# A change to a kernel

A Trainium2 kernel in raw Bass. Each change is traced through the code before it is run; then its result is given, and at the end why.

## The inputs

From the reference program:

~~~python
D_MODEL = 1024
BATCH = 1
SEQ = 256
DEPTH = 2
CHUNK = 64
EPS = 1e-6
GMLP_BLOCK = 128
A_HEADS = 4
A_WIDTH = D_MODEL // 2
A_HEAD_DIM = A_WIDTH // A_HEADS
POOL_WINDOWS = (2, 4, 8, 16)
B_GROUPS = len(POOL_WINDOWS)
B_WIDTH = D_MODEL // 2
B_GROUP_DIM = B_WIDTH // B_GROUPS
AB_IN_WIDTH = 2 * A_WIDTH + B_WIDTH
AB_OUT_WIDTH = A_WIDTH + B_WIDTH
RWKV_HEAD_DIM = 64
RWKV_HEADS = D_MODEL // RWKV_HEAD_DIM
DECAY_RANK = max(32, round(1.8 * D_MODEL ** 0.5 / 32) * 32)
AAA_RANK = max(32, round(1.8 * D_MODEL ** 0.5 / 32) * 32)
MV_RANK = max(32, round(1.3 * D_MODEL ** 0.5 / 32) * 32)
GATE_RANK = max(32, round(0.6 * D_MODEL ** 0.8 / 32) * 32)
GN_EPS = 64e-5
FFN_HIDDEN = ((8 * D_MODEL // 3 + 255) // 256) * 256
N_EVEN = (DEPTH + 1) // 2
N_ODD = DEPTH // 2
DEPTH_2 = 1
CONV_DIM = 1024
CONV_KERNEL = 31
N_HEADS = 8
QK_NOPE_DIM = 128
QK_ROPE_DIM = 64
V_HEAD_DIM = 128
Q_LORA_RANK = 384
KV_LORA_RANK = 256
ROPE_THETA = 10000.0
Q_BLOCK = 128
N_BRANCHES = 2
def setup_inputs(seed=0):
    out = dict(first_inputs(seed))
    for name, value in second_inputs(seed + 1).items():
        if name != "x":
            out[name + "_2"] = value
    return out
def setup_inputs(seed=0):
    import zlib
    import numpy as np
    out = dict(_drawn_inputs(seed))
    spreads = {}
    factors = {'ffn_norm': 2.889,
     'final_norm': 2.98,
     'sgu_gain': 6.13,
     'rwkv_w1': 8.0,
     'rwkv_w2': 8.0,
     'rwkv_a0': 3.2,
     'rwkv_a1': 3.386,
     'rwkv_a2': 3.439,
     'rwkv_k_k': 3.658,
     'rwkv_ln_w': 3.125,
     'rwkv_ln_b': 6.662,
     'b_ada_2': 3.875,
     'g_pre_mix_2': 7.677,
     'g_post_mix_2': 28.172,
     'g_pre_mlp_2': 24.687,
     'g_post_mlp_2': 30.048,
     'conv_b_2': 64.0,
     'conv_norm_g_2': 44.976,
     'conv_norm_b_2': 200.0,
     'q_norm_g_2': 8.0,
     'kv_norm_g_2': 8.0}
    for name, (base, spread) in spreads.items():
        noise = np.random.default_rng([zlib.crc32(name.encode()), seed]).standard_normal(out[name].shape)
        drawn = base * np.exp(spread * noise) if base else spread * noise
        out[name] = __import__('jax').numpy.asarray(drawn.astype(out[name].dtype))
    for name, factor in factors.items():
        out[name] = (out[name] * factor).astype(out[name].dtype)
    return out
~~~

## The kernel

This version passes the check below. Parts that the changes do not touch are left out, as marked.

~~~python
from contextlib import ExitStack
import numpy as np
import concourse.bass as bass
from concourse import mybir
F32 = mybir.dt.float32
F32R = mybir.dt.float32r
I32 = mybir.dt.int32
ACT = mybir.ActivationFunctionType
ALU = mybir.AluOpType
AX_X = mybir.AxisListType.X
P = 128
D = 1024
SEQ = 256
NT = SEQ // P
KT = D // P
EPS = 1e-6
GN_EPS = 64e-5
FFN = 2816
FC = 256
NFFN = FFN // FC
# ... lines 21 to 27 left out
RANK = 64
GRANK = 160
NH = 8
NOPE, ROPE, VD = 128, 64, 128
QL, KL = 384, 256
# ... lines 33 to 85 left out
SHARED = {
    "ff_act": (("ffn0.act", 22), ("ffn1.act", 22), ("mlp.act", 16)),
    "ff_mT": (("ffn0.mT", 11), ("ffn1.mT", 11), ("mlp.mT", 16)),
    "ff_h": (("ffn0.h", 11), ("ffn1.h", 11), ("mlp.h", 16)),
    "ff_gh": (("ffn0.gh", 11), ("ffn1.gh", 11), ("mlp.gh", 16)),
# ... lines 91 to 96 stand in the diff
    "pe_2": (("conv_T", 1), ("wst_T", 1), ("rw.T", 4)),
    "pe_3": (("mix0.T", 4), ("ffn1.T", 4)),
    "pe_4": (("spatial", 2), ("mod_T", 2)),
    "pe_5": (("pooled_T", 2), ("pre.T", 4)),
    "pe_6": (("yb_T", 2), ("gates_T", 1)),
    "pe_7": (("ya_T", 2), ("u_T", 4)),
    "pe_8": (("ffn0.T", 4), ("lq.T", 3)),
    "pe_9": (("mix1.T", 4), ("ro_T", 3)),
    "pe_10": (("rank_T", 2), ("at.s", 8)),
    "pe_11": (("logit", 8), ("at.T", 8)),
# ... lines 107 to 109 left out
    "pe_14": (("wkv.T", 4), ("cmean", 1)),
    "pe_15": (("wkv.gram", 8), ("cvar", 1)),
    "pe_16": (("wkv.gram_ts", 4), ("ym.T", 4)),
    "pe_17": (("wkv.x2", 4), ("pre2.T", 4)),
    "act_1": (("mix0.sq", 1), ("wkv.t4c", 4), ("gn_sq", 4), ("pre2.std", 2)),
    "act_2": (("mix0.std", 1), ("wkv.t8a", 4), ("gn_std", 4), ("pre2.xh", 4)),
    "act_3": (("mix0.xh", 8), ("wkv.r2a", 4), ("rw.xh", 4), ("post2.sq", 4)),
# ... lines 117 to 119 left out
    "act_7": (("zb_ready", 2), ("wkv.done", 4), ("fin.sq", 2)),
# ... lines 121 to 125 left out
    "act_13": (("c_act", 1), ("rw_mu", 1), ("glu.half", 1), ("glu_s", 8)),
# ... lines 127 to 132 left out
    "act_20": (("rkv.xh", 6), ("vt", 4)),
    "act_21": (("rkv", 12), ("at.pT", 8)),
# ... lines 135 to 196 left out
def B(name):
    return BASE.get(name, 0)
# ... lines 199 to 254 left out
def build(nc, A, masks_d, pool_d, out):
    plan = make_plan()
    ctx = ExitStack()
    with ctx:
# ... lines 259 to 261 left out
        def S(name):
            name = HOME.get(name, name)
            if name not in sems:
                sems[name] = ctx.enter_context(nc.semaphore(name.replace(".", "_")))
            return sems[name]
# ... lines 267 to 288 left out
        def W3(i, a, off=0, n=2048):
            return W(i, off, n).rearrange("p (a b) -> p a b", a=a)
# ... lines 291 to 300 left out
        def col(name, i=0):
            return cols[:, ROWS[name] + i:ROWS[name] + i + 1]
# ... lines 303 to 326 left out
        rank_wa = W3(6, KT, 0, 1024), W3(6, KT, 1024, 1024)
        rank_g = W3(8, KT, 0, KT * GRANK), W3(7, KT, 0, KT * GRANK)
# ... lines 329 to 349 left out
        def sources(name):
# ... lines 351 to 353 left out
            if what == "glu":
                v = flat.rearrange("p (a n) -> p a n", a=4)
                n0 = name[1] * 256
                return [(kblock(w_in, n0, 256, name[2]), v[:, :, 0:256]),
                        (kblock(w_in, D + n0, 256, name[2]), v[:, :, 256:512])]
            if what == "lat":
                n0, n = (LAT0, QL) if name[1] == 0 else (LAT0 + QL, KL + ROPE)
# ... lines 361 to 372 left out
        def _(sp):
# ... lines 374 to 390 left out
            def in_pieces(name, g):
                s, use, _, _ = plan.at[name]
                sp.wait_ge(w_used[s], use)
                for a, step in enumerate(("wkv.gkv", "wkv.x4", "wkv.t2", "wkv.t4")):
                    sp.wait_ge(S(step), B(step) + g + 1)
                    r0, n0 = name[2] * 512 + a * P, name[1] * 512
# ... lines 397 to 424 left out
            def rank_loads():
# ... lines 426 to 435 left out
                sp.dma_start(W(9, D, D), A["rwkv_k_a"][0].partition_broadcast(P)).then_inc(S("rw_vec"), 16)
                sp.dma_start(side[:, :], A["rwkv_r_k"][0].rearrange("h c -> (h c)").partition_broadcast(P)).then_inc(S("rw_vec"), 16)
            def load_ffn(l):
                uses, _ = plan.at[f"ffn{l}"]
                gate, up, down = A["ffn_w_gate"][l], A["ffn_w_up"][l], A["ffn_w_down"][l]
                def load_gu(c):
                    n0 = c * FC if isinstance(c, int) else sp.snap(c * FC)
# ... lines 443 to 462 left out
            def load_mlp():
                uses, _ = plan.at["mlp"]
                up, down = A["w_mlp_in_2"][0], A["w_mlp_out_2"][0]
                def load_up(s, c, use):
                    n0 = c * FC if isinstance(c, int) else sp.snap(c * FC)
                    sp.wait_ge(lo_ready[s], uses[s] + use)
                    sp.dma_start(raw[:, s, :].rearrange("p (a n) -> p a n", a=KT),
                                 up[:, bass.ds(n0, FC)].rearrange("(a p) n -> p a n", p=P)).then_inc(raw_loaded[s], 16)
# ... lines 471 to 477 left out
                with sp.Fori(0, NMLP // 2 - 1) as i:
# ... lines 479 to 484 left out
            sp.dma_start(h[:, :, :], A["x"][0].rearrange("(t p) n -> p t n", p=P)).then_inc(S("x_loaded"), 16)
            for name in plan.order[0:3]:
                load_block(name)
            sp.dma_start(W3(4, 4, 0, 512), A["sgu_w_s"][0].rearrange("h i j -> i h j")).then_inc(S("sgu_w"), 16)
            sp.dma_start(W(6, 256, D)[0:CK, :], A["conv_w_2"][0]).then_inc(S("conv_rows"), 16)
            sp.dma_start(W3(4, 4, 1024, 512), A["pool_w"][0].rearrange("g c d -> c g d")).then_inc(S("mixw"), 16)
            sp.dma_start(W(4, 1536, 512), A["sgu_gain"][0].partition_broadcast(P)).then_inc(S("mixw"), 16)
            sp.dma_start(W(3, 0, 12 * P), pool_d).then_inc(S("mixw"), 16)
            sp.dma_start(ccol, A["c_2"][0].rearrange("(p k) -> p k", k=KT)).then_inc(S("c_loaded"), 16)
            sp.dma_start(posi[:, :], A["positions_2"][0].rearrange("(t p) -> p t", p=P), allow_slow_non_contiguous=True).then_inc(S("pos"), 16)
# ... lines 495 to 506 left out
        ada_src = A["w_ada_2"][0].rearrange("(p k) n -> p k n", k=KT)
        NADA = 6 * D // 256
        ada_raw = [W3(w, KT) for w in (7, 9, 3, 4)]
        ada_acc = wide[:, 0:6 * D]
        @block.gpsimd
        def _(pool):
            nc.gpsimd.memset(ones[:, :], 1.0).then_inc(S("ones"), 1)
            pool.wait_ge(S("ones"), B("ones") + 1)
            nc.gpsimd.memset(lowr[64:65, 0:2 * SEQ], 1.0).then_inc(S("lowr_one"), 1)
            pool.wait_ge(S("wst"), B("wst") + 1)
            pool.wait_ge(S("lowr_one"), B("lowr_one") + 1)
# ... lines 518 to 524 stand in the diff
            pool.wait_ge(S("scaled"), B("scaled") + 16)
            pool.wait_ge(S("rkv"), B("rkv") + 12)
            def by_head(ap):
                return ap.rearrange("p (h c) -> p h c", c=HD)
            for hh in range(2):
                o, n0 = slice(512 * hh, 512 * hh + 512), B("fold") + 8 * hh
# ... lines 531 to 535 left out
                for t in range(NT):
                    bt = BTERM(W, side, gh_plain, gl_plain, hh, t)
                    pool.wait_ge(S("fold"), n0 + 1 + t)
                    nc.gpsimd.tensor_tensor(bt, bt, LN(wh_plain)[:, D + 512 * hh:D + 512 * hh + 512], ALU.add).then_inc(S("fold"), 1)
                pool.wait_ge(S("gate_out"), B("gate_out") + 2 * (hh + 1))
                for t in range(NT):
                    bt = BTERM(W, side, gh_plain, gl_plain, hh, t)
                    pool.wait_ge(S("fold"), n0 + 3 + t)
                    nc.gpsimd.tensor_tensor(bt, bt, GATE(xl_plain, hh, t), ALU.mult).then_inc(S("fold"), 1)
                for t in range(NT):
# ... lines 546 to 555 stand in the diff
        @block.tensor
        def _(pe):
            def mm3(o, lh, ll, rh, rl, start, stop):
# ... lines 559 to 594 left out
            def raw_transposes(name, kps):
                for kp in kps:
# ... lines 597 to 600 left out
                    m.then_inc(S(name + ".T"), 1)
            def norm_transposes(name):
                for t in range(NT):
                    pe.wait_ge(S(name + ".hn"), B(name + ".hn") + t + 1)
                    for kt in range(KT):
                        m = pe.transpose(ps[:, 4 + kt // 2, (kt % 2) * SEQ + t * P:(kt % 2) * SEQ + (t + 1) * P],
                                         hn[:, t, kt * P:(kt + 1) * P], ident)
                        if t == NT - 1 and kt % 2:
                            m.then_inc(S(name + ".T"), 1)
            def tile_transposes(name, t):
                for k in range(2):
# ... lines 612 to 614 left out
                    m.then_inc(S(name + ".T"), 1)
# ... lines 616 to 636 left out
            def ffn_loop(l, added):
# ... lines 638 to 644 left out
                def body(i, first, before_last=False):
                    if not first:
                        pe.wait_ge(S(f + ".h"), B(f + ".h") + i + 1)
                    gu_half(0, i + 1, 4)
                    pe.wait_ge(S(f + ".h"), B(f + ".h") + i + 1)
                    pe.wait_ge(S(f + ".h"), B(f + ".h") + 1)
                    hidden_transposes(f)
                    gu_half(1, i + 1, 4)
                    pe.wait_ge(S(f + ".gl"), B(f + ".gl") + i + 1)
                    pe.wait_ge(lo_ready[2], uses[2] + i + 1)
                    pe.wait_ge(lo_ready[2], uses[2] + 1)
                    down_part(2, 0, first)
                    if before_last:
                        pe.wait_ge(S(f + ".h"), B(f + ".h") + i + 2)
                        hidden_transposes(f)
                    down_part(2, 1, first).then_inc(w_used[2], 1)
# ... lines 661 to 676 left out
            def mlp_loop():
# ... lines 678 to 688 left out
                def body(c, s_next, use_next, before_last=False):
                    pe.wait_ge(S("mlp.act"), B("mlp.act") + c)
                    up(s_next, use_next, 0)
                    pe.wait_ge(S("mlp.h"), B("mlp.h") + c + 1)
                    pe.wait_ge(S("mlp.h"), B("mlp.h") + 1)
                    hidden_transposes("mlp")
                    up(s_next, use_next, 1)
                    pe.wait_ge(S("mlp.gl"), B("mlp.gl") + c + 1)
                    pe.wait_ge(lo_ready[2], uses[2] + c + 1)
                    pe.wait_ge(lo_ready[2], uses[2] + 1)
                    down_part(2, 0, False)
                    if before_last:
                        pe.wait_ge(S("mlp.h"), B("mlp.h") + c + 2)
                        hidden_transposes("mlp")
                    down_part(2, 1, False).then_inc(w_used[2], 1)
# ... lines 704 to 809 left out
            pe.wait_ge(S("rw_w1"), B("rw_w1") + 48)
            for part, x in enumerate((hT, xx)):
                for t in range(NT):
# ... lines 813 to 815 left out
                    else:
                        pe.wait_ge(S("mix1.xx"), B("mix1.xx") + t + 1)
                        pe.wait_ge(S("rw_mu"), B("rw_mu") + 1)
# ... lines 819 to 824 left out
            def turn_ranks():
                pe.wait_ge(S("rk"), B("rk") + 2)
                for t in range(NT):
                    turn(ps[0:RANK, 4, tok(t)], rk[:, t, 0:RANK])
                    turn(ps[0:RANK, 4, SEQ + t * P:SEQ + (t + 1) * P], rk[:, t, RANK:2 * RANK])
                    turn(ps[:, 5, tok(t)], rk[:, t, P:2 * P])
                    m = turn(ps[0:GRANK - P, 5, SEQ + t * P:SEQ + (t + 1) * P], rk[:, t, 2 * P:288])
                m.then_inc(S("rk_T"), 1)
            def logits(n):
                def products():
# ... lines 835 to 837 left out
                    for t in range(NT):
                        for c in range(2):
                            if n:
                                pe.wait_ge(S("sig"), B("sig") + 2 * t + c + 1)
                            pe.matmul(ps[:, 4 + 2 * t + c, :], lowr[0:RANK + 1, n * SEQ + t * P:n * SEQ + (t + 1) * P],
                                      W(4, n * D, D)[0:RANK + 1, c * 512:(c + 1) * 512], start=True, stop=True).then_inc(S("logit"), 1)
# ... lines 844 to 861 left out
            for n, what in enumerate("krv"):
                def rkv_free(c, n=n):
                    if n == 0:
                        pe.wait_ge(S("rk"), B("rk") + c + 1)
                    else:
                        pe.wait_ge(S("rkv"), B("rkv") + 4 * (n - 1) + 2 * c + 2)
                linear(what, "rkv.xl", 2, xcount=8 * n, free=rkv_free, after=between[n])
            rr, aa, vv = [W(w) for w in (0, 10, 6)]
# ... lines 870 to 876 stand in the diff
                half, slot = PLACE(name, p, e, q)
                if name == "xt":
                    name, slot = ("far", 2 * e + q - 2) if q >= 2 else ("xt0", slot)
# ... lines 880 to 887 left out
            def mul(g, b, l, r, at=0, w=CH):
                for p, e, q, half, to, j in units(l):
                    m = pe.matmul(bank(g, b + half)[to, at + j * w:at + (j + 1) * w], T(g, l, p, e, q), T(g, r, p, e, q, w),
                                  start=True, stop=True)
                return m
            def flip(g):
                if g >= 2:
                    pe.wait_ge(S("wkv.done"), B("wkv.done") + g - 1)
                    pe.wait_ge(S("wkv.st"), B("wkv.st") + g - 1)
                for q in range(4):
                    c = HEAD(g, HEADS(g, q))[0]
# ... lines 899 to 904 stand in the diff
            def gram(g):
                pe.wait_ge(S("wkv.ar"), B("wkv.ar") + g + 1)
                pe.wait_ge(S("wkv.bk"), B("wkv.bk") + g + 1)
# ... lines 908 to 941 left out
            def gram_v(g):
                pe.wait_ge(S("wkv.gk"), B("wkv.gk") + g + 1)
                for p, e, q, half, to, j in units("gk"):
                    v0 = HEAD(g, HEADS(g, q, e))[0]
                    m = pe.matmul(bank(g, 2 + half)[to, j * CH:(j + 1) * CH], T(g, "gk", p, e, q),
# ... lines 947 to 1345 left out
        def _(act):
# ... lines 1347 to 1351 left out
            def split_hi(s, use, loaded, width=SLOT):
# ... lines 1353 to 1357 left out
                act.activation(wh[:, s, 0:width], raw[:, s, 0:width], ACT.Copy).then_inc(hi_ready[s], 1)
# ... lines 1359 to 1366 left out
            def norm_std(name, ready, count):
                sqrt_table()
                act.wait_ge(S(ready), B(ready) + count)
                act.activation(hn[:, 1, :], h[:, 1, :], ACT.Square, scale=D ** -0.5, accum_out=nss[name][:, 1:2]).then_inc(S(name + ".sq"), 1)
# ... lines 1371 to 1376 left out
            def row_square(name, src, t, dst):
                act.activation(dst, src, ACT.Square, scale=D ** -0.5, accum_out=nss[name][:, t:t + 1]).then_inc(S(name + ".sq"), 1)
            def norm_hi(name, gain, base, dst=None, sem=".xh", kps=range(4)):
                for kp in kps:
                    act.wait_ge(S(name + ".T"), B(name + ".T") + kp + 1)
                    for j in range(2):
                        kt = 2 * kp + j
                        d = xh if dst is None else dst
                        act.activation(d[:, kt, :], ps[:, 4 + kp, j * SEQ:(j + 1) * SEQ], ACT.Identity,
                                       scale=col(gain, base + kt)).then_inc(S(name + sem), 1)
            def modulated(name, t, k, scale, shift, n):
                act.wait_ge(S(name + ".T"), B(name + ".T") + 2 * t + k + 1)
                for j in range(4):
                    kt = 4 * k + j
                    act.activation(hT_of[name][:, kt, t * P:(t + 1) * P], turned(name, t, k)[:, j, :], ACT.Identity,
                                   scale=scale[:, kt:kt + 1], bias=shift[:, kt:kt + 1]).then_inc(S(name + ".hA"), 1)
                act.wait_ge(S(name + ".hA"), B(name + ".hA") + 4 * n)
            def modulated_hi(name, t, k):
                o, tk = slice(4 * k, 4 * k + 4), slice(t * P, (t + 1) * P)
                act.activation(xh[:, o, tk], hT_of[name][:, o, tk], ACT.Copy).then_inc(S(name + ".xh"), 1)
            def split_in_place(name):
# ... lines 1398 to 1400 left out
                act.activation(wh[:, s, :], wl_plain[:, s * SLOT:(s + 1) * SLOT], ACT.Copy).then_inc(hi_ready[s], 1)
            def copy_hi(name, banks, kps=range(4)):
                for kp, b in enumerate(banks):
                    if kp not in kps:
                        continue
                    act.wait_ge(S(name + ".T"), B(name + ".T") + kp + 1)
                    act.activation(xh[:, 2 * kp:2 * kp + 2, :], ps[:, b, :].rearrange("p (a n) -> p a n", a=2), ACT.Copy)\
                       .then_inc(S(name + ".xh"), 1)
            def ffn_loop(f, uses, loads, per, fn, before_gh=None, after_gh=None, after_first=None):
                def gu(k, c):
                    split_hi(k, uses[k] + c, loads[k] + per[k] * c + per[k])
                def body(i, last):
                    if last:
                        split_hi(0, uses[0] + NFFN, loads[0] + per[0] * NFFN + per[2])
                    else:
                        gu(0, i + 1)
                    act.wait_ge(w_used[1], uses[1] + i + 1)
                    if not isinstance(i, int):
                        act.wait_ge(S(f + ".h"), B(f + ".h") + i)
                        act.wait_ge(S(f + ".h"), B(f + ".h") + 1)
                    elif i > 0:
                        act.wait_ge(S(f + ".h"), B(f + ".h") + i)
                    for t in range(NT):
                        act.activation(silu[:, t, :], ps[:, FFN_BANK(i) + t, 0:FC], fn, scale=nrs[f][:, t:t + 1]).then_inc(S(f + ".act"), 1)
                    if not last:
                        gu(1, i + 1)
                    elif before_gh:
                        before_gh()
                    act.wait_ge(S(f + ".mT"), B(f + ".mT") + i + 1)
                    if not last:
                        act.wait_ge(w_used[2], uses[2] + i)
                    act.wait_ge(S(f + ".mT"), B(f + ".mT") + 1)
                    act.activation((xh if last else gh)[:, 0:2, :], ps[:, 6, :].rearrange("p (a n) -> p a n", a=2), ACT.Copy).then_inc(S(f + ".gh"), 1)
                    if not last:
# ... lines 1435 to 1444 stand in the diff
                uses, loads = plan.at["mlp"]
                def up(s, use):
                    split_hi(s, uses[s] + use, loads[s] + 16 * use + 16)
                def body(c, s, use, more):
                    if isinstance(c, int) and c == 0:
                        split_hi(2, uses[2], loads[2] + 16)
                    act.wait_ge(w_used[s], uses[s] + use + 1)
                    if not (isinstance(c, int) and c == 0):
                        act.wait_ge(S("mlp.h"), B("mlp.h") + c)
                        act.wait_ge(S("mlp.h"), B("mlp.h") + 1)
                    act.activation(silu[:, :, :], ps[:, 4 + s, :].rearrange("p (t n) -> p t n", t=NT), ACT.Relu)\
                       .then_inc(S("mlp.act"), 1)
                    if more:
                        up(s, use + 1)
                    if isinstance(c, int) and c == NMLP - 1:
                        split_hi(0, uses[0] + NMLP // 2, loads[0] + 16 * (NMLP // 2) + 16)
                    elif not (isinstance(c, int) and c == 0):
                        split_hi(2, uses[2] + c, loads[2] + 16 * c + 16)
                    act.wait_ge(S("mlp.mT"), B("mlp.mT") + c + 1)
                    last = isinstance(c, int) and c == NMLP - 1
                    if not last:
                        act.wait_ge(w_used[2], uses[2] + c)
                    act.wait_ge(S("mlp.mT"), B("mlp.mT") + 1)
                    act.activation((xh if last else gh)[:, 0:2, :], ps[:, 6, :].rearrange("p (a n) -> p a n", a=2), ACT.Copy).then_inc(S("mlp.gh"), 1)
                body(0, 0, 0, True)
                with act.Fori(0, NMLP // 2 - 2) as i:
                    body(i * 2 + 1, 1, i, True)
                    body(i * 2 + 2, 0, i + 1, True)
                body(NMLP - 3, 1, NMLP // 2 - 2, True)
                body(NMLP - 2, 0, NMLP // 2 - 1, False)
                body(NMLP - 1, 1, NMLP // 2 - 1, False)
            act.dma_start(masks[:, 0:MHEAD], masks_d[:, 0:MHEAD]).then_inc(S("masks"), 16)
            act.dma_start(W(6, 0, P), A["vectors"][0:P, :]).then_inc(S("rows"), 16)
            act.dma_start(W(6, P, P)[0:CONVW - P, :], A["vectors"][P:CONVW, :]).then_inc(S("rows"), 16)
# ... lines 1479 to 1493 left out
            for t in range(NT):
                act.activation(za[:, t, 0:AW], ps[:, t, :], ACT.Gelu, scale=nrs["mix0"][:, t:t + 1]).then_inc(S("u_ready"), 1)
            split(("ab_in", 1, 1), ("ab_in", 2, 0), ("ab_in", 2, 1))
            used(act, ("ab_in", 1, 1))
            for t in range(NT):
                act.activation(za[:, t, AW:D], ps[:, 2 + t, :], ACT.Gelu, scale=nrs["mix0"][:, t:t + 1]).then_inc(S("v_ready"), 1)
# ... lines 1500 to 1502 left out
            for t in range(NT):
                act.activation(zb[:, t, :], ps[:, t, :], ACT.Copy, scale=nrs["mix0"][:, t:t + 1]).then_inc(S("zb_ready"), 1)
            split(("ab_out", 0, 0), ("ab_out", 0, 1))
            used(act, ("ab_in", 2, 1))
            for b in range(2):
                act.wait_ge(S("yb_T"), B("yb_T") + b + 1)
                for j in range(2):
                    kt = 2 * b + j
                    act.activation(xh[:, 4 + kt, :], ps[:, 4 + b, j * SEQ:(j + 1) * SEQ], ACT.Identity,
                                   scale=col("pool_scale", kt)).then_inc(S("ab.yh"), 1)
            for b in range(2):
                act.wait_ge(S("ya_T"), B("ya_T") + b + 1)
                act.activation(xh[:, 2 * b:2 * b + 2, :], ps[:, 6 + b, :].rearrange("p (a n) -> p a n", a=2), ACT.Copy)\
# ... lines 1516 to 1521 left out
            norm_hi("ffn0", "ffn_norm", 0, kps=(2, 3))
            norm_std("ffn0", "mix0.add", 4)
# ... lines 1524 to 1536 stand in the diff
            ffn_loop("ffn0", u_, l_, (32, 32, 16), ACT.Silu, lambda: split(("k", 0, 0)), first_k_block, ranks_by_mix)
            for t in range(NT):
                act.wait_ge(S("ffn0.add"), B("ffn0.add") + 2 * (t + 1))
# ... lines 1540 to 1542 left out
            for t, k in ((0, 1), (1, 0)):
                act.wait_ge(S("mix1.T"), B("mix1.T") + 2 * t + k + 1)
                for j in range(4):
                    kt = 4 * k + j
                    act.activation(hT_of["mix1"][:, kt, t * P:(t + 1) * P], turned("mix1", t, k)[:, j, :], ACT.Identity,
                                   scale=col("mix_norm", KT + kt)).then_inc(S("mix1.hA"), 1)
# ... lines 1549 to 1552 left out
            rkv = {"k": W3(5, NT), "r": W3(4, NT), "v": W3(6, NT)}
            mixes = {"k": W3(3, KT), "r": W3(2, KT), "v": W3(3, KT)}
            def mix_hi(n, what, k):
# ... lines 1556 to 1558 left out
                act.activation(xh[:, 4 * k:4 * k + 4, :], mixes[what][:, 4 * k:4 * k + 4, :], ACT.Copy).then_inc(S("rkv.xh"), 1)
            def take(n, what, c):
                used(act, (what, c, 1))
                for t in range(NT):
                    act.activation(rkv[what][:, t, c * 512:(c + 1) * 512], ps[:, 2 * c + t, :], ACT.Copy).then_inc(S("rkv"), 1)
# ... lines 1564 to 1570 left out
            for t in range(NT):
                act.wait_ge(S("rank_T"), B("rank_T") + t + 1)
                act.activation(rk[:, t, 0:P], ps[:, 2 * t, 0:P], ACT.Copy)
                act.activation(rk[:, t, P:288], ps[:, 2 * t + 1, 0:GRANK], ACT.Copy).then_inc(S("rk"), 1)
            act.wait_ge(S("rk_T"), B("rk_T") + 1)
            act.activation(lowr[0:RANK, 0:SEQ], ps[0:RANK, 4, 0:SEQ], ACT.Tanh).then_inc(S("rank"), 1)
            act.activation(lowr[0:RANK, SEQ:2 * SEQ], ps[0:RANK, 4, SEQ:2 * SEQ], ACT.Copy).then_inc(S("rank"), 1)
            act.activation(lowr[:, 2 * SEQ:3 * SEQ], ps[:, 5, 0:SEQ], ACT.Sigmoid)
            act.activation(lowr[0:GRANK - P, 3 * SEQ:4 * SEQ], ps[0:GRANK - P, 5, SEQ:2 * SEQ], ACT.Sigmoid).then_inc(S("rank"), 1)
# ... lines 1580 to 1603 left out
            act.wait_ge(S("rkv.xl"), B("rkv.xl") + 24)
            def decay_exps(n):
# ... lines 1606 to 1611 left out
                act.activation(W(buf, 512, 512), ps[:, 4 + n, :], ACT.Exp, scale=DECAY).then_inc(S("cum_read"), 1)
# ... lines 1613 to 1640 left out
            def out_of_pair(sem, dst, done, before=None):
                def step(g):
# ... lines 1643 to 1645 left out
                    act.activation(tmps[g % 2][dst].rearrange("p (x b n) -> p b x n", x=2, b=2),
                                   banks(g, 0).rearrange("p b (x n) -> p b x n", x=2), ACT.Copy).then_inc(S("wkv." + done), 1)
                return step
            def out_of_one(sem, b, dst, done, n):
                def step(g):
                    act.wait_ge(S("wkv." + sem), B("wkv." + sem) + g + 1)
                    act.activation(tmps[g % 2][dst][:, 0:n], bank(g, b)[:, 0:n], ACT.Copy).then_inc(S("wkv." + done), 1)
                return step
            def gkv_out(g):
                act.wait_ge(S("wkv.gkv"), B("wkv.gkv") + g + 1)
                act.activation(tmps[g % 2]["ga"].rearrange("p (b j x c) -> p b j x c", b=2, j=4, x=2)[:, :, :, 0, :],
                               banks(g, 2, 256).rearrange("p b (j c) -> p b j c", j=4), ACT.Copy).then_inc(S("wkv.gkvc"), 1)
            def h_out(g):
                act.wait_ge(S("wkv.q"), B("wkv.q") + g + 1)
                act.wait_ge(S("wkv.eh"), B("wkv.eh") + g + 1)
                act.activation(W3(0, NT)[:, g % 2, HALF(g)].rearrange("p (b i c) -> p b i c", b=2, i=4),
                               banks(g, 0).rearrange("p b (i c) -> p b i c", i=4)[:, :, :, 0:64], ACT.Copy).then_inc(S("wkv.hc"), 1)
            def e_out(g):
                act.wait_ge(S("wkv.qT"), B("wkv.qT") + g + 1)
                act.activation(E2(wide, g % 2, 4 * (g // 2), 4), bank(g, 0), ACT.Copy).then_inc(S("wkv.done"), 1)
            y = W3(0, NT)
            def gate_out(hh, t):
                act.wait_ge(S("gate_T"), B("gate_T") + 2 * hh + t + 1)
                act.activation(GATE(xl_plain, hh, t), ps[:, 2 + 4 * t, :], ACT.Copy).then_inc(S("gate_out"), 1)
# ... lines 1670 to 1722 left out
            copy_hi("rw", RW_BANKS, (0, 1))
            for t in range(NT):
                group_square(1, t)
# ... lines 1726 to 1731 stand in the diff
            norm_hi("ffn1", "ffn_norm", KT, kps=(0, 1))
            split_hi(1, u_[1], l_[1] + 32)
            norm_hi("ffn1", "ffn_norm", KT, kps=(2, 3))
            norm_std("ffn1", "mix1.add", 4)
            act.wait_ge(S("ffn1.rs"), B("ffn1.rs") + 1)
            act.dma_start(W(8, 0, D), A["final_norm"].partition_broadcast(P)).then_inc(S("fin_vec"), 16)
            act.dma_start(W(6, 0, D), A["g_post_mix_2"][0].partition_broadcast(P)).then_inc(S("post_vec"), 16)
            act.dma_start(W(6, D, D), A["g_post_mlp_2"][0].partition_broadcast(P)).then_inc(S("post_vec"), 16)
            def second_glu_block():
# ... lines 1741 to 1744 left out
                act.activation(wh[:, s, 0:1024], raw[:, s, 0:1024], ACT.Copy).then_inc(S("glu.half"), 1)
                act.activation(wh[:, s, 1024:SLOT], raw[:, s, 1024:SLOT], ACT.Copy).then_inc(hi_ready[s], 1)
            ffn_loop("ffn1", u_, l_, (32, 32, 16), ACT.Silu, lambda: split(("glu", 0, 0)), second_glu_block)
            for t in range(NT):
# ... lines 1749 to 1756 left out
                act.activation(nsd["pre"][:, t:t + 1], nsd["fin"][:, t:t + 1], ACT.Sqrt, scale=EPS, bias=nss["pre"][:, t:t + 1])\
# ... lines 1758 to 1773 left out
            def u_put(c):
                act.wait_ge(S("u_T"), B("u_T") + c + 1)
                act.activation(up_[:, 2 * c:2 * c + 2, CK - 1:CK - 1 + SEQ], ps[:, 4 + c, :].rearrange("p (a n) -> p a n", a=2),
                               ACT.Copy).then_inc(S("u_put"), 1)
# ... lines 1778 to 1788 left out
            for t in range(NT):
                act.activation(lat[:, t, 0:QL], ps[:, t, 0:QL], ACT.Copy).then_inc(S("lat"), 1)
# ... lines 1791 to 1793 left out
            for t in range(NT):
                act.activation(lat[:, t, QL:704], ps[:, 2 + t, 0:KL + ROPE], ACT.Copy).then_inc(S("lat"), 1)
# ... lines 1796 to 1801 left out
            for c in range(4):
# ... lines 1803 to 1809 left out
                else:
                    for kt in range(5):
                        act.wait_ge(S("lq.T"), B("lq.T") + kt // 2 + 1)
                        act.activation(xh[:, kt, :], ps[:, 4 + kt // 2, (kt % 2) * SEQ:(kt % 2 + 1) * SEQ], ACT.Identity,
                                       scale=col("q_norm_g_2", kt) if kt < 3 else col("kv_norm_g_2", kt - 3)).then_inc(S("lq.xh"), 1)
# ... lines 1815 to 1954 left out
        def _(v):
# ... lines 1956 to 1999 left out
            def modulated(name, t, k, scale, shift):
                v.wait_ge(S(name + ".T"), B(name + ".T") + 2 * t + k + 1)
                for j in range(4):
                    kt = 4 * k + j
                    v.tensor_scalar(hT_of[name][:, kt, t * P:(t + 1) * P], turned(name, t, k)[:, j, :], scale[:, kt:kt + 1],
                                    shift[:, kt:kt + 1], ALU.mult, ALU.add).then_inc(S(name + ".hT"), 1)
            def modulation(n, m_, scale, gain):
                v.wait_ge(S("mod_T"), B("mod_T") + n + 1)
                link(v.tensor_copy(modc[:, m_ * KT:(m_ + 2) * KT], ps[:, n, m_ * KT:(m_ + 2) * KT]))
                v.scalar_tensor_tensor(out=scale, in0=modc[:, (m_ + 1) * KT:(m_ + 2) * KT], scalar=1.0, in1=cols[:, ROWS[gain]:ROWS[gain] + KT],
# ... lines 2010 to 2022 left out
            def down_done(f, uses, t, c):
                if (t, c) == (NT - 1, 1):
                    v.wait_ge(w_used[0], uses[0] + NFFN + 1)
# ... lines 2026 to 2037 left out
            def ada(count):
                for _ in range(min(count, len(ada_left))):
                    j, k, b = ada_left.pop(0)
                    buf, n = 2 * (j % 2) + b, 16 * j + 2 * k + b
                    if k == 0:
# ... lines 2043 to 2049 stand in the diff
                def body(i, last):
                    split_lo(0, uses[0] + i + 1)
                    if not (isinstance(i, int) and i == 0):
                        v.wait_ge(S(f + ".mT"), B(f + ".mT") + i)
                    for t in range(NT):
                        v.wait_ge(S(f + ".act"), B(f + ".act") + i * 2 + t + 1)
                        if not isinstance(i, int):
                            v.wait_ge(S(f + ".act"), B(f + ".act") + 1)
                        m = v.scalar_tensor_tensor(out=hmid[:, t, :], in0=ps[:, FFN_BANK(i) + t, FC:2 * FC], scalar=nrs[f][:, t:t + 1],
                                                   in1=silu[:, t, :], op0=ALU.mult, op1=ALU.mult)
                    m.then_inc(S(f + ".h"), 1)
                    if not last:
                        ada(ride[0])
                        split_lo(1, uses[1] + i + 1)
                        ada(ride[1])
                    elif before_gl:
                        before_gl()
                    v.wait_ge(S(f + ".gh"), B(f + ".gh") + i + 1)
                    if not isinstance(i, int):
                        v.wait_ge(S(f + ".gh"), B(f + ".gh") + 1)
                    hi, lo = (xh, xl) if last else (gh, gl)
                    v.tensor_tensor(lo[:, 0:2, :], ps[:, 6, :].rearrange("p (a n) -> p a n", a=2), f32(hi[:, 0:2, :]), ALU.subtract)\
                     .then_inc(S(f + ".gl"), 1)
                    if not last:
                        split_lo(2, uses[2] + i)
                        ada(ride[2])
                body(0, False)
                if any(ride):
                    for i in range(1, NFFN - 1):
                        body(i, False)
                else:
                    with v.Fori(1, NFFN - 1) as i:
                        body(i, False)
                body(NFFN - 1, True)
            def mlp_loop():
                uses, _ = plan.at["mlp"]
                def body(c, s, use, more):
                    if isinstance(c, int) and c == 0:
                        split_lo(2, uses[2])
                    else:
                        v.wait_ge(S("mlp.mT"), B("mlp.mT") + c)
                    v.wait_ge(S("mlp.act"), B("mlp.act") + c + 1)
                    if not isinstance(c, int):
                        v.wait_ge(S("mlp.act"), B("mlp.act") + 1)
                    v.tensor_tensor(hmid[:, :, :], silu[:, :, :], silu[:, :, :], ALU.mult).then_inc(S("mlp.h"), 1)
                    if more:
                        split_lo(s, uses[s] + use + 1)
                    if isinstance(c, int) and c == NMLP - 1:
                        split_lo(0, uses[0] + NMLP // 2)
                    elif not (isinstance(c, int) and c == 0):
                        split_lo(2, uses[2] + c)
                    v.wait_ge(S("mlp.gh"), B("mlp.gh") + c + 1)
                    if not isinstance(c, int):
                        v.wait_ge(S("mlp.gh"), B("mlp.gh") + 1)
                    hi, lo = (xh, xl) if isinstance(c, int) and c == NMLP - 1 else (gh, gl)
                    v.tensor_tensor(lo[:, 0:2, :], ps[:, 6, :].rearrange("p (a n) -> p a n", a=2), f32(hi[:, 0:2, :]), ALU.subtract)\
                     .then_inc(S("mlp.gl"), 1)
# ... lines 2107 to 2175 left out
            def gained_turn(t, k):
                v.wait_ge(S("mix1.T"), B("mix1.T") + 2 * t + k + 1)
# ... lines 2178 to 2200 left out
            def mix(i, dst):
                for kt in range(KT):
                    m = v.scalar_tensor_tensor(out=dst[:, kt, :], in0=xx[:, kt, :], scalar=col("rwkv_mu", i * KT + kt), in1=hT[:, kt, :],
                                               op0=ALU.mult, op1=ALU.add)
                m.then_inc(S("mixed"), 1)
            def mix_lo(n, src, k):
                v.wait_ge(S("rkv.xh"), B("rkv.xh") + 2 * n + k + 1)
                o = slice(4 * k, 4 * k + 4)
                v.tensor_tensor(xl[:, o, :], src[:, o, :], f32(xh[:, o, :]), ALU.subtract).then_inc(S("rkv.xl"), 4)
            mix(2, W3(3, KT))
            split(("k", 0, 1))
            mix_lo(0, W3(3, KT), 0)
            mix_lo(0, W3(3, KT), 1)
            split(("k", 1, 0))
            mix(0, W3(2, KT))
            v.wait_ge(S("rkv.xl"), B("rkv.xl") + 8)
            mix(3, W3(3, KT))
            split(("k", 1, 1), ("r", 0, 0))
            mix_lo(1, W3(2, KT), 0)
            split(("r", 0, 1))
            mix_lo(1, W3(2, KT), 1)
# ... lines 2222 to 2229 left out
            v.wait_ge(S("rw_vec"), B("rw_vec") + 48)
            v.wait_ge(S("rkv"), B("rkv") + 4)
# ... lines 2232 to 2245 left out
            link(v.scalar_tensor_tensor(out=rate, in0=kk, scalar=-1.0, in1=rate, op0=ALU.mult, op1=ALU.mult))
            def bonus(c):
                o = slice(c * 512, (c + 1) * 512)
# ... lines 2249 to 2257 stand in the diff
            v.tensor_reduce(bon, heads(t0), AX_X, ALU.add).then_inc(S("bonus"), 1)
            split(("v", 1, 0))
            bk = wide[:, 2048:3 * 2048].rearrange("p (t q x c) -> p t q x c", t=NT, q=RH // 2, x=2)
# ... lines 2261 to 2291 left out
            def bk_out(g):
                v.wait_ge(S("wkv.T"), B("wkv.T") + g + 1)
# ... lines 2294 to 2314 left out
            def one_more(sem, b, dst, done):
                def step(g):
                    v.wait_ge(S("wkv." + sem), B("wkv." + sem) + g + 1)
                    v.tensor_tensor(tmps[g % 2][dst].rearrange("p (b q c) -> p b q c", b=2, q=4),
                                    banks(g, b, 256).rearrange("p b (q c) -> p b q c", q=4), mask24("unit"), ALU.add)\
                     .then_inc(S("wkv." + done), 1)
                return step
            def one_more_than(src, ready, dst, done, free=None):
                def step(g):
# ... lines 2324 to 2326 left out
                    v.tensor_tensor(eight(tmps[g % 2][dst]), eight(tmps[g % 2][src]), mask8("unit"), ALU.add).then_inc(S("wkv." + done), 1)
                return step
            def out_of_one(sem, b, dst, done, n):
                def step(g):
                    v.wait_ge(S("wkv." + sem), B("wkv." + sem) + g + 1)
                    v.tensor_copy(tmps[g % 2][dst][:, n:2 * n], bank(g, b)[:, 0:n]).then_inc(S("wkv." + done), 1)
# ... lines 2333 to 2393 left out
                v.tensor_tensor(y[:, t, o], y[:, t, o], BTERM(W, side, gh_plain, gl_plain, hh, t), ALU.add).then_inc(S("y_gated"), 1)
# ... lines 2395 to 2769 left out
    b, o = divmod(kt - KT + 4, 2)
    return ps[:, 6 + b, o * SEQ:(o + 1) * SEQ]
# ... lines 2772 to 2777 stand in the diff
    return 8 * (g // 2) + 2 * q + e
def HALF(g):
# ... lines 2780 to 2821 left out
def kernel(**inputs):
# ... lines 2823 to 2826 left out
    for name in INS:
        a = np.ascontiguousarray(inputs[name])
        arrays[f"in_{name}"] = a
        aps[name] = nc.dram_tensor(f"in_{name}", a.shape, mybir.dt.from_np(a.dtype), kind="ExternalInput").ap()
    a = np.concatenate([np.reshape(inputs[name], (-1, P)) for name, _ in VECTORS])
    arrays["vectors"] = a
    aps["vectors"] = nc.dram_tensor("vectors", a.shape, F32, kind="ExternalInput").ap()
# ... lines 2834 to 2836 left out
    aps["ada_bias"] = nc.dram_tensor("ada_bias", a.shape, F32, kind="ExternalInput").ap()
# ... lines 2838 to 2845 left out
~~~

## The check

Each version is built for the chip and then run in the instruction-level simulator with its race detector on. The run must end, and the outputs must be finite and agree with the reference within bounds. A version can fail by a data race, a semaphore race, a deadlock, NaN or inf, wrong values, a read of memory that it has not written, or a refusal by the build. The simulator fills memory that was never written with NaN and refuses most reads of bytes that still belong to an earlier tile. The race detector takes semaphore waits and drains, with what follows from them, as order. Queue order serves between TensorE's matmuls and transposes, except in the row-tile case below; on another engine it does not order a compute instruction's write after an earlier compute instruction's read, whatever the distance. It also counts as data races, when nothing orders them, two engines on one PSUM bank and 32-partition quadrant, reads included; two matmuls from different row tiles of one tiling mode into one bank and quadrant; and two Pool instructions in which different Q7 cores both read or both write the same 16 partitions, the cores being counted from each operand's start partition. A wait on an engine's compute instruction covers its earlier compute instructions. Most reads of SBUF or PSUM bytes last written under another tensor's name are refused, padding included.

## Change 1, to the kernel above

~~~diff
--- before.py
+++ after.py
@@ -91,6 +91,7 @@
     "ff_gl": (("ffn0.gl", 11), ("ffn1.gl", 11), ("mlp.gl", 16)),
     "dma_1": (("conv_rows", 16), ("wkv.a0", 128), ("fin_vec", 16)),
     "dma_2": (("more_masks", 16), ("wkv.a1", 128), ("post_vec", 32)),
+    "dma_3": (("rw_vec", 48), ("acc_bias2", 16)),
     "pool_1": (("ones", 1), ("fold", 16)),
     "pool_2": (("lowr_one", 1),),
     "pe_1": (("cols_T", 1), ("y_T", 4)),
@@ -518,7 +519,8 @@
             nc.gpsimd.memset(W3(4, 4, 512, 512)[64:128, :, 0:64], 0.0).then_inc(S("wst_masked"), 1)
             def load_ada(j):
                 for b in range(2):
-                    pool.dma_start(ada_raw[2 * (j % 2) + b], ada_src[:, :, (2 * j + b) * 256:(2 * j + b + 1) * 256])\
+                    n0 = ADA_AT(2 * j + b)
+                    pool.dma_start(ada_raw[2 * (j % 2) + b], ada_src[:, :, n0:n0 + 256])\
                         .then_inc(S(f"ada{2 * (j % 2) + b}"), 16)
             vv = W3(6, NT)
             pool.wait_ge(S("wst_masked"), B("wst_masked") + 1)
@@ -546,10 +548,13 @@
                     gate = GATE(xl_plain, hh, t)
                     pool.wait_ge(S("fold"), n0 + 5 + t)
                     nc.gpsimd.tensor_tensor(gate, gate, LN(wh_plain)[:, o], ALU.mult).then_inc(S("fold"), 1)
-            pool.wait_ge(S("rw.T"), B("rw.T") + 4)
+            pool.wait_ge(S("wkv.done"), B("wkv.done") + NG)
+            pool.wait_ge(S("wkv.st"), B("wkv.st") + NG)
+            pool.wait_ge(S("y_gated"), B("y_gated") + 2)
             load_ada(0)
-            pool.dma_start(ada_acc, A["ada_bias"]).then_inc(S("acc_bias"), 16)
             load_ada(1)
+            pool.wait_ge(S("y_T"), B("y_T") + 4)
+            pool.dma_start(ada_acc[:, 2 * D:], A["ada_bias"][:, 2 * D:]).then_inc(S("acc_bias"), 16)
             for j in range(2, NADA // 2):
                 pool.wait_ge(S("ada_step"), B("ada_step") + 16 * (j - 1))
                 load_ada(j)
@@ -870,7 +875,7 @@
             tmps = WKV_TMP(W, raw)
             pe.wait_ge(S("scaled"), B("scaled") + 16)
             pe.wait_ge(S("pc"), B("pc") + 1)
-            pe.wait_ge(S("rkv"), B("rkv") + 12)
+            pe.wait_ge(S("rkv"), B("rkv") + 10)
             def bank(g, i):
                 return ps[:, 4 * (g % 2) + i, :]
             def T(g, name, p, e, q, w=CH):
@@ -899,6 +904,9 @@
                     o = (q % 2) * SEQ
                     turn(bank(g, q // 2)[:, o:o + P], aa[:, c:c + P])
                     turn(bank(g, q // 2)[:, o + P:o + SEQ], rr[:, c:c + P])
+                if g == 0:
+                    pe.wait_ge(S("rkv"), B("rkv") + 12)
+                for q in range(4):
                     for x in range(2):
                         m = turn(bank(g, 2 + x)[:, q * P:(q + 1) * P], BK(wide, g, HEADS(g, q), x, P))
                 m.then_inc(S("wkv.T"), 1)
@@ -1435,10 +1443,11 @@
                         split_hi(2, uses[2] + i, loads[2] + per[2] * i + per[2])
                     elif after_gh:
                         after_gh()
-                body(0, False)
-                if after_first:
-                    after_first()
-                with act.Fori(1, NFFN - 1) as i:
+                for n in range(3):
+                    body(n, False)
+                    if after_first:
+                        after_first(n)
+                with act.Fori(3, NFFN - 1) as i:
                     body(i, False)
                 body(NFFN - 1, True)
             def mlp_loop():
@@ -1524,13 +1533,14 @@
             act.wait_ge(S("c_loaded"), B("c_loaded") + 16)
             act.activation(ccol, ccol, ACT.Silu).then_inc(S("c_act"), 1)
             act.wait_ge(S("ffn0.rs"), B("ffn0.rs") + 1)
-            def ranks_by_mix():
-                act.wait_ge(S("rw_w1"), B("rw_w1") + 48)
+            def ranks_by_mix(n):
+                if n == 0:
+                    act.wait_ge(S("rw_w1"), B("rw_w1") + 48)
+                w, i, a, b = ((rank_wa, 1, 0, RANK), (rank_wa, 4, RANK, 2 * RANK), (rank_g, 5, 0, GRANK))[n]
                 for kt in range(KT):
-                    for dst_, src_, i, a, b in ((rank_wa[1], rank_wa[0], 1, 0, RANK), (rank_wa[1], rank_wa[0], 4, RANK, 2 * RANK),
-                                                (rank_g[1], rank_g[0], 5, 0, GRANK)):
-                        m = act.activation(dst_[:, kt, a:b], src_[:, kt, a:b], ACT.Copy, scale=col("rwkv_mu", i * KT + kt))
-                m.then_inc(S("rw_mu"), 1)
+                    m = act.activation(w[1][:, kt, a:b], w[0][:, kt, a:b], ACT.Copy, scale=col("rwkv_mu", i * KT + kt))
+                if n == 2:
+                    m.then_inc(S("rw_mu"), 1)
             def first_k_block():
                 sqrt_table()
                 split(("k", 0, 1))
@@ -1726,6 +1736,7 @@
             for t in range(NT):
                 group_std(1, t)
             copy_hi("rw", RW_BANKS, (2, 3))
+            act.dma_start(ada_acc[:, 0:2 * D], A["ada_bias"][:, 0:2 * D]).then_inc(S("acc_bias2"), 16)
             split(("o",) + O_ORDER[3])
             u_, l_ = plan.at["ffn1"]
             split_hi(0, u_[0], l_[0] + 32)
@@ -2043,7 +2054,9 @@
                         v.wait_ge(S(f"ada{buf}"), B(f"ada{buf}") + 16 * (j // 2 + 1))
                     else:
                         v.wait_ge(S("ada_step"), B("ada_step") + n - 1)
-                    o = ada_acc[:, (2 * j + b) * 256:(2 * j + b + 1) * 256]
+                    o = ada_acc[:, ADA_AT(2 * j + b):ADA_AT(2 * j + b) + 256]
+                    if k == 0 and b == 0 and ADA_AT(2 * j) == 0:
+                        v.wait_ge(S("acc_bias2"), B("acc_bias2") + 16)
                     v.scalar_tensor_tensor(out=o, in0=ada_raw[buf][:, k, :], scalar=ccol[:, k:k + 1], in1=o,
                                            op0=ALU.mult, op1=ALU.add).then_inc(S("ada_step"), 1)
             def ffn_loop(f, uses, ride=(0, 0, 0), before_gl=None):
@@ -2249,9 +2262,9 @@
                 v.wait_ge(S("rkv"), B("rkv") + 4 + 2 * (c + 1))
                 link(v.tensor_tensor(t0[:, :, o], r[:, :, o], k[:, :, o], ALU.mult))
                 return v.tensor_tensor(t0[:, :, o], t0[:, :, o], side[:, o].unsqueeze(1).to_broadcast([P, NT, 512]), ALU.mult)
+            mix_lo(2, W3(3, KT), 0)
             split(("v", 0, 0))
             bonus(0)
-            mix_lo(2, W3(3, KT), 0)
             split(("v", 0, 1))
             mix_lo(2, W3(3, KT), 1)
             link(bonus(1))
@@ -2772,6 +2785,8 @@
 def DIAGS(W, lowr):
     one = [W(3, o, P) for o in range(0, TAP_BATCH * P, P)]
     return one, [W(8, o, P) for o in range(0, 1024, P)] + [lowr[:, 512 + o:512 + o + P] for o in range(0, 512, P)]
+def ADA_AT(n):
+    return (n * 256 + 2 * D) % (6 * D)
 T_BANK = {"mix1": (4, 6), "pre": (4, 6), "pre2": (6, 0)}
 NG = 4
 def HEADS(g, q, e=0):
~~~

### Trace

1. The hunks in order.
 - SHARED: new home `dma_3` for `rw_vec` (48) and `acc_bias2` (16).
 - `load_ada`: DRAM columns start at `ADA_AT(2j+b)`.
 - Pool tail: the `rw.T` wait becomes `wkv.done`, `wkv.st` and `y_gated` waits. The bias load covers columns 2D onward and comes after a `y_T` wait.
 - TensorE: `rkv` wait 12 becomes 10, and `flip` is split with a wait of 12 at g == 0.
 - ScalarE `ffn_loop`: three unrolled trips, `after_first(n)`, and Fori from 3.
 - `ranks_by_mix(n)`: one third of the work per call.
 - ScalarE queue: DMA of bias columns 0:2D.
 - VectorE `ada`: rotated columns and an `acc_bias2` wait.
 - VectorE: `mix_lo(2, ..., 0)` moves ahead of `split(("v", 0, 0))` and `bonus(0)`.
 - New `ADA_AT`.

2. `dma_3`. Can an `acc_bias2` increment meet the `rw_vec` wait? `rw_vec` takes 0 to 48 and `acc_bias2` takes 48 to 64. The printed VectorE wait `v.wait_ge(S("rw_vec"), B("rw_vec") + 48)` precedes the scaling and the whole wkv chain. The ScalarE DMA is issued after `copy_hi("rw", RW_BANKS, (2, 3))`, which waits for `rw.T` + 3 and + 4. Those transposes depend on VectorE work behind the `rw_vec` wait. The two are therefore ordered, and all 48 have arrived before the 16 begin. A wait for 64 needs all 16 of the second load.

3. `ADA_AT`. `(n*256 + 2048) % 6144` gives n=0 → 2048, n=1 → 2304, n=15 → 5888, n=16 → 0, n=23 → 1792. Each 256-wide piece stays inside 6144 and the map is one to one. `load_ada` reads source columns at the same place where `ada` adds them (`o = ada_acc[:, ADA_AT(2 * j + b):...]`). For n=0 both are 2048:2304; for n=17 both are 256:512. Values land in their own columns.

4. Bias arrival. Columns 2D: serve n=0..15 and `acc_bias` covers those; its VectorE wait is not printed, but its name and count are unchanged. Columns 0:2D serve n=16..23. The guard `k == 0 and b == 0 and ADA_AT(2 * j) == 0` is true only at j=8 (n=16). Both b=1 at j=8 and every later j follow on the same engine, after the wait. The ada steps belong to ffn1's rides, after the ScalarE DMA is queued, and that DMA needs nothing from ada, so there is no cycle.

5. Is the low part of `wide` free when ScalarE loads it? `E2(wide, ...)` and the wkv operands lie in `wide`. `rw.T` + 4 is the condition under which the passing code loaded the whole accumulator, and `copy_hi` has waited for it. VectorE and TensorE users ahead of that are ordered with it. ScalarE's own E2 writes come back through TensorE. The upper part is now loaded after `y_T` + 4, together with `wkv.done`, `wkv.st` and the first `y_gated` pair. `bk = wide[:, 2048:3 * 2048]` sits exactly in that upper part; its readers, `flip` and the wkv products, end before `wkv.done` and `wkv.st` reach 4. The last of the TensorE matmuls that `y_T` counts come after. The exact columns of E2 are left out; any reader among the matmuls that `y_T` counts is covered by `y_T`.

6. The early weight loads. `load_ada(0)` fills W 7 and W 9, and `load_ada(1)` fills W 3 and W 4, earlier than before. `WKV_TMP` uses W slots; `wkv.done` + 4 and `wkv.st` + 4 close the last group. `BTERM` takes W, side, gh_plain and gl_plain, and VectorE reads it at the `y_gated` instructions; the wait of 2 covers hh=0. Whether hh=1 lies in W is left out, as is the destination of `group_square(1, t)`, which can run after this point. No printed line places either in W 3, 4, 7 or 9. The printed lines leave this open but show no clash. Pool's own earlier fold writes to bt for hh=0 were read by VectorE by the time `y_gated` reaches 2.

7. Could the added Pool waits deadlock? `wkv.done`, `wkv.st`, `y_gated` and `y_T` come from ScalarE, TensorE and VectorE. Pool's fold work, which `y_gated` needs, is issued before these waits. The matmuls that `y_T` counts need nothing from `load_ada`. No cycle appears.

8. TensorE and PSUM. `take` increments `rkv` per (what, c, t): k gives 1-4, r 5-8, v with c=0 gives 9 and 10, and c=1 gives 11 and 12. It reads `ps[:, 2 * c + t, :]`, so c=0 uses banks 0 and 1, and c=1 uses banks 2 and 3. After `rkv` + 10, `flip(0)` writes `bank(0, q // 2)`, that is banks 0 and 1 only, already read. `pe.wait_ge(S("rkv"), B("rkv") + 12)` then stands before `bank(g, 2 + x)`, banks 2 and 3. A ScalarE read beside a TensorE write of one bank would be the collision the Trainium skill's PSUM page describes; the two waits keep them apart.

9. Operands of the early turns are aa (W 10) and rr (W 0), covered by the `scaled` wait; vv (W 6) is read later, after 12. For g=1..3 the split loop only reorders turns, and the single `wkv.T` increment still follows the last one. Since matmuls complete in program order, it covers the bank 0 and 1 turns.

10. ScalarE loop. Trips 0, 1, 2 are Python integers. At i=1 it waits `.h` + 1, at i=2 `.h` + 2; Fori runs 3 to 9 and the last body is 10, giving 11 trips as before. `gu(0, i + 1)` counts are 1, 2, 3 and then dynamic, and `split_hi(2, uses[2] + i, ...)` stays in step. In ffn1 `after_first` is None, guarded by `if after_first`.

11. `ranks_by_mix`. n=0: W 6, first half into second half, columns 0:64, mu 1. n=1: columns 64:128, mu 4. n=2: W 8 into W 7, 160 columns, mu 5. This matches the removed table. `rw_w1` + 48 is awaited at n=0, before all three. `rw_mu` rises once, at n=2, and a wait on it covers the earlier ScalarE instructions. Its place in `act_13`, after `c_act`, is unchanged. TensorE waits on `rw_mu` only after ffn0.

12. The moved `mix_lo(2, ..., 0)`. It writes `xl[:, 0:4, :]`, which TensorE read for r. Does losing `bonus(0)` in front lose a guard? `bonus(0)` waits `rkv` + 6, which is r with c=0 only; r with c=1 reads the same xl afterwards, so that wait never protected the write. The protection is `rkv.xh` + 5, from ScalarE's `mix_hi`, which overwrites xh's same half and must itself follow those products; its wait lines (1556 to 1558) are left out. `mix_lo(1, ...)` rests on the same signal.

13. Order and deadlock there. `rkv.xl` still grows 20 then 24. ScalarE's xh for v needs r's blocks consumed, and nothing printed makes it depend on VectorE's v split or `bonus(0)`. The bonus dependencies remain: the inner `link` is kept, and `link(bonus(1))` stands before the reduce.

14. The consumer of the accumulator: `modulation(n, ...)` reads `mod_T`, and the TensorE waits ahead of it are left out. If one waited for part of `ada_step`, the rotation would matter; nothing printed shows that.

15. Forecast: no printed line yields a fault. The riskiest new access is the early `load_ada` into W 3, 4, 7 and 9, closed as far as shown by the `wkv.done`, `wkv.st` and `y_gated` waits. Next is `flip(0)` in banks 0 to 3, closed by the waits for 10 and 12. Were it to fail, a data race on a W slot would come first.

Verdict before the run: it passes the check (chance of passing: 80 in 100).

### Result

The version passed the check. It also gave the right result on a Trainium2 chip.

## Why change 1 passed

A near version failed with a semaphore race:

~~~text
SemaphoreRace: DVE (I-7754) waits for semaphore $149 acc_bias >= 16, which can be met by Pool (I-460) (incremented it to 16) and also by Pool (I-462) (incremented it to 32): on hardware the wait may pass after either.
~~~

From that version to this one:

~~~diff
--- before.py
+++ after.py
@@ -92,4 +92,5 @@
     "dma_1": (("conv_rows", 16), ("wkv.a0", 128), ("fin_vec", 16)),
     "dma_2": (("more_masks", 16), ("wkv.a1", 128), ("post_vec", 32)),
+    "dma_3": (("rw_vec", 48), ("acc_bias2", 16)),
     "pool_1": (("ones", 1), ("fold", 16)),
     "pool_2": (("lowr_one", 1),),
@@ -555,6 +556,4 @@
             pool.wait_ge(S("y_T"), B("y_T") + 4)
             pool.dma_start(ada_acc[:, 2 * D:], A["ada_bias"][:, 2 * D:]).then_inc(S("acc_bias"), 16)
-            pool.wait_ge(S("rw.T"), B("rw.T") + 4)
-            pool.dma_start(ada_acc[:, 0:2 * D], A["ada_bias"][:, 0:2 * D]).then_inc(S("acc_bias"), 16)
             for j in range(2, NADA // 2):
                 pool.wait_ge(S("ada_step"), B("ada_step") + 16 * (j - 1))
@@ -1738,4 +1737,5 @@
                 group_std(1, t)
             copy_hi("rw", RW_BANKS, (2, 3))
+            act.dma_start(ada_acc[:, 0:2 * D], A["ada_bias"][:, 0:2 * D]).then_inc(S("acc_bias2"), 16)
             split(("o",) + O_ORDER[3])
             u_, l_ = plan.at["ffn1"]
@@ -2057,5 +2057,5 @@
                     o = ada_acc[:, ADA_AT(2 * j + b):ADA_AT(2 * j + b) + 256]
                     if k == 0 and b == 0 and ADA_AT(2 * j) == 0:
-                        v.wait_ge(S("acc_bias"), B("acc_bias") + 32)
+                        v.wait_ge(S("acc_bias2"), B("acc_bias2") + 16)
                     v.scalar_tensor_tensor(out=o, in0=ada_raw[buf][:, k, :], scalar=ccol[:, k:k + 1], in1=o,
                                            op0=ALU.mult, op1=ALU.add).then_inc(S("ada_step"), 1)
~~~

The accumulator's bias now arrives in two DMAs: columns from 2D on by Pool, columns 0:2D by ScalarE. The place most easily broken is how VectorE tells the two completions apart. Here each has its own count: the first increments `acc_bias`, the second `acc_bias2`, and the late wait is `v.wait_ge(S("acc_bias2"), B("acc_bias2") + 16)`, placed before the first piece with `ADA_AT(2 * j) == 0`, at j=8. `acc_bias2` follows `rw_vec` in `dma_3`, whose 48 were awaited much earlier.

In the near version both DMAs incremented `acc_bias`, the second issued by Pool after an `rw.T` wait, with no wait on the first's completion between them. The message shows it: a DVE wait for `acc_bias` >= 16 can be met by Pool I-460 (to 16) and also by I-462 (to 32). The rule comes from the check and the message; the DMA page gives its hardware reason: with two DMAs in flight on one semaphore, increments of the later can fill the count awaited for the earlier.

PSUM is kept safe by `pe.wait_ge(S("rkv"), B("rkv") + 12)` before `flip(0)` writes banks 2 and 3, which ScalarE still reads for v's second half.

The trace in hindsight. The forecast was right. Steps 2 and 4 hold the deciding ground: separate counts for the two bias loads, and the wait at j=8. The trace never asked whether two DMAs could meet one wait on `acc_bias`; step 15 instead named the early `load_ada` as riskiest. Step 8 closed the bank question with real numbers. Steps 5, 6, 12 and 14 rested in part on left-out lines: the columns of E2, the W slots of `BTERM` and `group_square`, `mix_hi`'s waits, and TensorE's waits ahead of `mod_T`. The run found no race at any of them, so for the checker those doubts are settled.

To carry over. When one load is split into two DMAs that can be in flight together, check that each increment that a wait does not count is on another semaphore, or is ordered after that wait or after the increments that the wait counts.
